# A change to a kernel

A Trainium2 kernel in raw Bass for eight cores. Each change is traced through the code before it is run; then its result is given, and at the end why.

## The inputs

From the reference program:

~~~python
D_MODEL = 1024
BATCH = 1
SEQ = 1024
DEPTH = 1
HG_HEADS = 4
HG_DK = 128
HG_DV = 128
HG_W = HG_HEADS * HG_DK
HG_VW = HG_HEADS * HG_DV
HG_CHUNK = 64
SB_HEADS = 8
SB_DH = 64
SB_W = SB_HEADS * SB_DH
DA_HEADS = 4
DA_DH = 64
DA_DV = 2 * DA_DH
DA_QK = DA_HEADS * 2 * DA_DH
DA_W = DA_HEADS * DA_DV
REL_BUCKETS = 32
REL_MAX_DIST = 128
D_FF = 2816
CONV_W = 3
Q_BLOCK = 128
N_BRANCH = 3
RMS_EPS = 1e-6
IN_SPLITS = (HG_W, HG_W, HG_VW, HG_VW,
             SB_W, SB_W, SB_W,
             DA_QK, DA_QK, DA_W,
             N_BRANCH * D_MODEL)
IN_WIDTH = sum(IN_SPLITS)
kernel_name = 'hybrid_hgrn2_stickbreak_diffattn_block'
_drawn_inputs = setup_inputs
def setup_inputs(seed: int = 0) -> dict:
    key = jax.random.key(seed)
    ks = jax.random.split(key, 18)
    def nrm(k, shape, scale):
        return jax.random.normal(k, shape, jnp.float32) * scale
    ff2 = 2 * D_FF
    return {
        'x': nrm(ks[0], (BATCH, SEQ, D_MODEL), 1.0),
        'attn_norm_w': 1.0 + nrm(ks[1], (DEPTH, D_MODEL), 0.05),
        'w_in': nrm(ks[2], (DEPTH, D_MODEL, IN_WIDTH), D_MODEL ** -0.5),
        'hgrn_lower_bounds': nrm(ks[3], (DEPTH, HG_W), 0.5),
        'hgrn_onorm_w': 1.0 + nrm(ks[4], (DEPTH, HG_DV), 0.05),
        'w_hgrn_out': nrm(ks[5], (DEPTH, HG_VW, D_MODEL), HG_VW ** -0.5),
        'w_sb_out': nrm(ks[6], (DEPTH, SB_W, D_MODEL), SB_W ** -0.5),
        'diff_lambda': nrm(ks[7], (DEPTH, 4, DA_DH), 0.1),
        'diff_onorm_w': 1.0 + nrm(ks[8], (DEPTH, DA_DV), 0.05),
        'w_diff_out': nrm(ks[9], (DEPTH, DA_W, D_MODEL), DA_W ** -0.5),
        'rel_bias': nrm(ks[10], (REL_BUCKETS, DA_HEADS), 0.5),
        'w_out': nrm(ks[11], (DEPTH, D_MODEL, D_MODEL), D_MODEL ** -0.5),
        'ffn_norm_w': 1.0 + nrm(ks[12], (DEPTH, D_MODEL), 0.05),
        'w_up': nrm(ks[13], (DEPTH, D_MODEL, ff2), D_MODEL ** -0.5),
        'conv_w': nrm(ks[14], (DEPTH, CONV_W, ff2), CONV_W ** -0.5),
        'conv_b': nrm(ks[15], (DEPTH, ff2), 0.01),
        'w_down': nrm(ks[16], (DEPTH, D_FF, D_MODEL), D_FF ** -0.5),
        'final_norm_w': 1.0 + nrm(ks[17], (D_MODEL,), 0.05),
    }
def setup_inputs(seed=0):
    import zlib
    import numpy as np
    out = dict(_drawn_inputs(seed))
    spreads = {}
    factors = {'hgrn_onorm_w': 3.697, 'conv_b': 8.0, 'diff_onorm_w': 3.813, 'ffn_norm_w': 3.15}
    for name, (base, spread) in spreads.items():
        noise = np.random.default_rng([zlib.crc32(name.encode()), seed]).standard_normal(out[name].shape)
        drawn = base * np.exp(spread * noise) if base else spread * noise
        out[name] = __import__('jax').numpy.asarray(drawn.astype(out[name].dtype))
    for name, factor in factors.items():
        out[name] = (out[name] * factor).astype(out[name].dtype)
    return out
~~~

## The kernel

This version passes the check below. Parts that the changes do not touch are left out, as marked.

~~~python
from contextlib import ExitStack
import math
import numpy as np
import concourse.bass as bass
from concourse import mybir
F32 = mybir.dt.float32
F32R = mybir.dt.float32r
I32 = mybir.dt.int32
ALU = mybir.AluOpType
ACT = mybir.ActivationFunctionType
AX = mybir.AxisListType
CORES = 8
P = 128
S = 1024
D = 1024
KT = D // P
HALF = 512
NT = S // P
HALO = 2
HALO_ROWS = 32
NQ = P + HALO
OWN = slice(HALO, NQ)
HEADS = 4
DH = 64
BT = 512 // P
LEVELS = 7
STEPS = LEVELS + 1
FT = 2816 // P
# ... lines 29 to 33 left out
QK_SCALE = DH ** -0.5
HG_SCALE = P ** -0.5
LAM_INIT = 0.8 - 0.6 * math.exp(0.0)
BUCKETS, MAX_DIST = 32, 128
# ... lines 38 to 47 left out
OWN_FIRST, OWN_BETWEEN = 4, 3
X_SLOT = (0, 1, 2, 3, 4, 2, 3, 0)
NORMS = (2, 3, 0, 4, 1, 5, 6, 7)
PAST = S - P
ASC = S + 1
DESC = 2 * P - 1
ROW = ASC + DESC
ROW_PART = -(-ROW // ROW_GROUPS)
HG, SB, DA = range(3)
LEFT, RIGHT, BOTH = range(3)
W_IN = {"hq": 0, "hf": 4, "hv": 8, "hg": 12, "sq": 16, "sk": 20, "sv": 24, "dq": 28, "dk": 32, "dv": 36, "gate": 40}
SLOTS, LATE_SLOTS = 4, 3
RAW_SLOTS, W_RAW, K_RAW, V_RAW, A_RAW = 9, 8, 8, 2, 4
BANKS = 4
# ... lines 62 to 79 left out
    for kind, args in mlp_sequence():
        units.append(("up", args[0] + FT * args[1]) if kind == "up" else ("down", args[0]))
    return units
UNITS = make_units()
AT = {u: n for n, u in enumerate(UNITS)}
def own_after(q):
    units = [(kind, u) for kind in "QG" for u in range(4)]
    at = q - OWN_FIRST
# ... lines 88 to 100 left out
    add = lambda kind, args, unit, parts=KT: groups.append((kind, args, AT[unit], parts))
    values = lambda b, w: [add("V", (b, half, i), ("in", W_IN[w] + 2 * (half == RIGHT))) for half, i in value_order(b)]
# ... lines 103 to 106 left out
        for kind, u in own_after(q):
# ... lines 108 to 136 left out
GROUPS = make_groups()
GROUP_AT = {(kind, args): g for g, (kind, args, _, _) in enumerate(GROUPS)}
def last_unit(g, part):
    kind, args, unit, parts = GROUPS[g]
# ... lines 141 to 145 left out
    if kind in ("F", "K"):
# ... lines 147 to 150 left out
def used_events():
    at = {AT["down", f]: ("down_ps", f + 1) for f in range(FT)}
# ... lines 153 to 156 left out
USED = used_events()
# ... lines 158 to 164 left out
LATE = SPLIT_OF[AT["down", 0]]
def before(i):
    size, first = (SLOTS, 0) if i < LATE else (LATE_SLOTS, LATE)
    return SPLITS[i - size] if i - size >= first else None
# ... lines 169 to 172 left out
def count_to(by, engine, i):
    return sum(by(m) == engine for m in range(i + 1))
def is_plain(g):
    kind, args = GROUPS[g][:2]
# ... lines 177 to 190 stand in the diff
    waiting, consumed = [], set()
    def parts_of(*names, together=1):
        out = []
        for first in range(0, len(names), together):
            block = names[first:first + together]
            counts = [1 if name[0] == "down" else GROUPS[GROUP_AT[name]][3] for name in block]
            for part, name in [(part, name) for part in range(counts[0]) for name in block]:
# ... lines 198 to 201 left out
                unit, count = (AT["down", name[1][0]], 1) if down else (GROUPS[g][2], last_unit(g, part))
# ... lines 203 to 205 left out
                at = state["split"]
                if state["part"] - state["hi"] >= HI_GAP and at < len(SPLITS):
                    if state["used"] > (AT["branch", DA, KT // 2 - 1] if before(at) is None else before(at)):
                        steps.append(("hi", at))
                        waiting.append((state["part"] + (LO_LAG if at >= LATE else 0), at))
# ... lines 211 to 218 left out
    def run(parts, between=()):
        between = list(between)
        for n, steps in enumerate(parts):
            while between and between[0][0] <= n:
                order.append(between.pop(0)[1])
            order.extend(steps)
        order.extend(step for _, step in between)
    def wide(steps):
        return [(at if at <= 16 else 16 + (at - 16) // 2 if at <= 112 else at - 48, step) for at, step in steps]
    values = lambda b: parts_of(*[("V", (b, half, i)) for half, i in value_order(b)])
# ... lines 229 to 231 left out
    for q in range(CHUNKS):
# ... lines 233 to 236 left out
        at = lambda n, *steps: [(n, step) for step in steps]
# ... lines 238 to 278 left out
    run(values(SB), wide(
        [(3, ("hg_state", 2)), (20, ("hg_halo", 2)), (20, ("hg_turn", 3))] + levels[:1]
        + levels[1:2] + [(30, ("hg_state", 3))] + levels[2:4] + [(41, ("hg_halo", 3))] + levels[4:]))
    order.append(("sb_setup",))
# ... lines 283 to 290 stand in the diff
    da = [(4, ("da_bias",)), (5, ("da_halo", 0)), (4, ("da_halo_exp",)), (9, ("da_logits", 0, 0)), (3, ("da_halo_norm",)),
          (6, ("da_logits", 0, 1)), (4, ("da_exp", 0)), (6, ("da_halo", 1)), (10, ("da_comb", 0)), (21, ("da_turn", 0))]
# ... lines 293 to 296 left out
    da += [(6, ("da_pv", HEADS - 1)), (6, ("fin", DA, 0)), (8, ("fin_mm", DA)), (6, ("fin", DA, 1))]
# ... lines 298 to 307 left out
    run(parts_of(*[("out", (d,)) for d in range(BANKS, KT)]))
    order.append(("norm2",))
    sequence = mlp_sequence()
    run(parts_of(*sequence[:BANKS], together=2))
    mlp = parts_of(*sequence[BANKS:])
    run(mlp, [(len(mlp) - at, ("up_tail", 2 * FT + n)) for n, at in enumerate((3,))])
    order.append(("norm3",))
    assert not waiting
    return order
# ... lines 317 to 329 stand in the diff
def make_places():
    step_at = {}
    for at, step in enumerate(ORDER):
        step_at[step] = at
    group_end = {}
    for g, (_, _, unit, parts) in enumerate(GROUPS):
# ... lines 336 to 343 left out
    for count, at in ((RAW_SLOTS, lambda i: 0),
                      (W_RAW, lambda i: group_end[SPLITS[LATE - SLOTS + i // 2]]),
                      (K_RAW, lambda i: step_at["da_logits", HEADS - 1, 1]),
                      (V_RAW, lambda i: step_at["da_pv", HEADS - 1]),
                      (A_RAW, lambda i: step_at["evac", GROUP_AT["y", (DA, KT - 1)]])):
# ... lines 349 to 351 left out
    places, issue, last = [], [], 0
    for n in range(len(UNITS)):
        at, slot = min(free)
        free.remove((at, slot))
        last = max(last, at, step_at["norm", 2] if n == SLOTS else step_at["norm", 0] if n == SLOTS + OWN_BETWEEN else 0)
# ... lines 357 to 362 left out
    eng.matmul(out, a_hi, b_hi, start=start, stop=False, skip_group_check=True)
    eng.matmul(out, a_hi, b_lo, start=False, stop=False, skip_group_check=True)
    return eng.matmul(out, a_lo, b_hi, start=False, stop=stop, skip_group_check=True)
def f32(ap):
    return ap.bitcast(F32)
def at_least(eng, sem, value):
    if value > 0:
        eng.wait_ge(sem, value)
# ... lines 371 to 376 left out
v_hi values_out q_hi zeroed
sg_ok abs_ok exp_ok lnf_ok logf_ok tiny_ok scan_ok arg_ok hg_x vrow_ps vrow_ok turned newest_ok
# ... lines 379 to 385 stand in the diff
c0_ok c1_ok silu_ok a_ok a_hi a_lo down_ps sq3_ok mean3_ok ln3_ok r3_ok yw3_ok y3_dve y3_act stored
"""
def program(nc, dram, out):
    with ExitStack() as outer:
# ... lines 390 to 392 left out
        bias_rows = nc.dram_tensor("bias_rows", [HEADS, ROW], F32).ap()
        def sb(ctx, name, shape, dt=F32):
            return ctx.enter_context(nc.sbuf_tensor(name, shape, dt))
        stay = outer
        with ExitStack() as early:
            W = sb(early, "W", [P, SLOTS, 2, KT, P], F32R)
# ... lines 399 to 419 left out
        region_a, region_b = ExitStack(), ExitStack()
# ... lines 421 to 431 left out
        with ExitStack() as hg:
# ... lines 433 to 438 left out
            sg, later = oT[HG], oT[SB][:].rearrange("p h q -> p (h q)")
            q4 = later[:, 0:HEADS * P].rearrange("p (h t) -> p h t", h=HEADS)
            q_halo = later[:, HEADS * P:HEADS * NQ].rearrange("p (h t) -> p h t", h=HEADS)
# ... lines 442 to 444 left out
            levels = sb(hg, "hg_levels", [P, STEPS, P], I32)
            by_head = lambda ap: ap.rearrange("p (h t) -> p h t", h=HEADS)
# ... lines 447 to 463 stand in the diff
        region_a.close()
        da_q = sb(region_a, "da_q", [P, HEADS, 2, NQ], F32R)
        hq = sb(region_a, "da_hq", [P, HEADS, HALO_ROWS])
        bias = sb(region_a, "da_bias", [P, 2, S])
        bias_h = sb(region_a, "da_bias_h", [P, S])
        lg = sb(region_a, "da_lg", [P, 2, S])
        lgh = sb(region_a, "da_lgh", [P, S])
        wT = sb(region_a, "da_wT", [P, NT, NQ])
        wf = sb(region_a, "da_wf", [P, NT, 8])
# ... lines 473 to 504 left out
        ps = [outer.enter_context(nc.psum_tensor(f"ps{i}", [P, 2 * HALF], F32)) for i in range(4)]
        bank = lambda b: ps[b // 2][:, (b % 2) * HALF:(b % 2 + 1) * HALF]
        T0, T1 = ps[2], ps[3]
# ... lines 508 to 510 left out
        g_of = lambda kind, *args: GROUP_AT[kind, args]
        root_at = lambda q: 2 + q if q < RAW_CHUNKS else q % 2
        past_k = g_of("K", DA, 3, 1) + 1
        lead = lambda ap: ap.rearrange("p h q -> p (h q)")
        halves = lambda ap, l: ap.rearrange("p (b two t) -> p b two t", two=2, t=P >> (l + 1))
        xslot = lambda l: (hge[:, 0:HALF], hge[:, HALF:S], logf[:, 0:HALF])[l % 3]
        kq = logf[:, HALF:S]
# ... lines 518 to 533 stand in the diff
            eng.wait_ge(s["zc_dve" if masked else "zc_act"], count)
        def raw_of(n):
            slot = PLACES[n]
            for tiles, count in ((raw, RAW_SLOTS), (raw_w, W_RAW), (raw_k, K_RAW), (raw_v, V_RAW), (raw_a, A_RAW)):
                if slot < count:
                    return tiles[:, slot]
                slot -= count
        def x_of(q):
            return xr[X_SLOT[q]][:]
        def x_loaded(eng, q):
            eng.wait_ge(x_in[X_SLOT[q]], 16 if q < X_SLOTS else 32)
        def raw_loaded(eng, n):
            eng.wait_ge(raw_in[n % IN_FLIGHT], 16 * (n // IN_FLIGHT + 1))
        def split_wait(eng, i):
            engine = lo_by(i)
            eng.wait_ge(s[f"lo_{engine}"], count_to(lo_by, engine, i))
        def out_wait(eng, g):
            count = sum(is_plain(n) == is_plain(g) for n in range(g + 1))
            eng.wait_ge(s["values_out" if is_plain(g) else "evacuated"], count)
        def used_wait(eng, n):
            signal, count = USED[n]
# ... lines 555 to 569 left out
        def _(sp):
# ... lines 571 to 616 left out
            for at, step in enumerate(ORDER):
# ... lines 618 to 631 left out
                elif kind == "da_load":
                    sp.wait_ge(s["done"], past_k)
                    src = bias_rows[0, ASC:ASC + P]
                    src = bass.AP(src.tensor, src.offset, [[1, P], [ROW, HEADS], [1, P]])
# ... lines 636 to 640 left out
                    for r in range(4):
                        src = bias_rows[0, r % 2:r % 2 + PAST]
                        src = bass.AP(src.tensor, src.offset, [[ROW, HEADS], [1, PAST]])
# ... lines 644 to 662 left out
        def _(pool):
            pool.memset(ones[:], 1.0).then_inc(s["ones_ok"], 1)
            def copy(out_ap, in_ap):
                return pool.tensor_scalar(out_ap, in_ap, 1.0, 0.0, ALU.mult, ALU.add)
            def split_hi(n):
                if hi_by(n) == "pool":
                    make_hi(pool, n)
                    copy(ring(n, 0), raw_of(SPLITS[n])).then_inc(s["hi_pool"], 1)
            def split_lo(n):
                if lo_by(n) == "pool":
# ... lines 673 to 678 stand in the diff
                copy(bias[:, u % 2, 0:P], own_bias[:, u]).then_inc(s["pad_ok"], 1)
            for step in ORDER:
                kind, args = step[0], step[1:]
                if kind == "hi":
                    split_hi(args[0])
                elif kind == "lo":
                    split_lo(args[0])
                elif kind == "hg_gate":
# ... lines 687 to 691 left out
                    out_wait(pool, g_of("V", HG, RIGHT, 0))
                    copy(v_own[:], v_plain[:, 0, 0]).then_inc(s["zeroed"], 1)
                elif kind == "hg_diag":
                    pool.wait_ge(s["arg_ok"], HEADS)
                    pool.memset(suffix[:, 0:HALF], 0.0).then_inc(s["zeroed"], 1)
                elif kind == "sb_setup":
# ... lines 698 to 717 stand in the diff
                    pool.memset(bias_h[:, P:S], 0.0).then_inc(s["zeroed"], 1)
                    pool.memset(bias_h[:, 0:P], CAUSAL)
                elif kind == "da_bias":
                    pool.wait_ge(s["halo_in"], 16 * 5)
                    pool.tensor_tensor(bias_h[:, P:S], bias_h[:, P:S], pad[:, P:S], ALU.add).then_inc(s["pad_ok"], 1)
# ... lines 723 to 725 left out
                elif kind == "da_turn":
# ... lines 727 to 729 left out
                    at_least(pool, s["da_pv"], u)
                    copy(wT[:, :, 0:HALO], wf[:, :, u::HEADS]).then_inc(s["halo_put"], 1)
# ... lines 732 to 734 left out
        def _(act):
            act.preload_act_table_set(EXP_LN)
            def split_hi(n):
# ... lines 738 to 743 stand in the diff
                if kind == "V":
                    b, half, i = args
                    act.wait_ge(s["done"], g + 1)
                    if b == SB and (half, i) in ((LEFT, 0), (BOTH, 2)):
                        act.wait_ge(s["state_ps"], 2 if half == LEFT else HEADS)
                    if b == DA and i == 0:
                        act.wait_ge(s["pv_ok"], 2 * NB if half == LEFT else SB_STEPS)
                    cols = value_cols(half)
                    ps_g = ps_g[:, 0:cols.stop - cols.start]
                    if b == SB and i == 0 and half == LEFT:
                        act.wait_ge(s["zeroed"], 2)
                    if b == HG and i < RAW_CHUNKS:
                        act.wait_ge(s["col_ok"], i + 1)
                        act.activation(v_plain[:, i, 0, cols], ps_g, ACT.Identity, scale=column[:, i:i + 1]).then_inc(s["values_out"], 1)
                    elif b != SB:
                        act.activation(v_plain[:, i, 0, cols], ps_g, ACT.Copy).then_inc(s["values_out"], 1)
                    else:
                        act.activation(v[:, i, 0, cols], ps_g, ACT.Copy).then_inc(s["v_hi"], 1)
                elif kind == "K":
                    b, u, h = args
                    act.wait_ge(s["done"], g + 1)
                    cols = slice(HALF * h, HALF * (h + 1))
# ... lines 766 to 772 stand in the diff
                elif kind == "F":
                    u, h = args
                    n = 2 * u + h
                    cols = slice(HALF * h, HALF * (h + 1))
                    act.wait_ge(s["done"], g + 1)
                    at_least(act, s["turned"], u)
                    act.activation(hge[:, cols], ps_g, ACT.Abs).then_inc(s["abs_ok"], 1)
                    act.wait_ge(s["abs_ok"], n + 1)
                    act.activation(hge[:, cols], hge[:, cols], ACT.Exp, scale=-1.0).then_inc(s["exp_ok"], 1)
                    act.wait_ge(s["exp_ok"], n + 1)
                    act.activation(hge[:, cols], hge[:, cols], ACT.Ln, bias=1.0).then_inc(s["lnf_ok"], 1)
                    if h == 1:
                        out_wait(act, g)
                        act.activation(f128[:, u:u + 1], logf[:, P:P + 1], ACT.Exp).then_inc(s["tiny_ok"], 1)
                        act.activation(k128[:, u:u + 1], hge[:, P:P + 1], ACT.Exp, scale=-1.0).then_inc(s["tiny_ok"], 1)
                        act.wait_ge(s["arg_ok"], u + 1)
                        act.activation(key4[:, u], hge[:, 0:P], ACT.Exp)
                        act.activation(hge[:, P:S], hge[:, P:S], ACT.Exp).then_inc(s["hg_x"], 1)
                elif kind == "Q" and args[0] == DA:
# ... lines 792 to 795 left out
                    for h in range(2):
                        rows = slice(DH * h, DH * (h + 1))
                        act.activation(hq[rows, u, HALO * h:HALO * (h + 1)], ps_g[rows, 0:HALO], ACT.Copy,
                                       scale=QK_SCALE).then_inc(s["q_hi"], 1)
# ... lines 800 to 805 left out
            def up(n):
                if n < 2 * FT:
# ... lines 808 to 812 left out
                    act.activation(c[:, f % C_SLOTS, i], bank(g % BANKS)[:, OWN], ACT.Identity, bias=taps[:, 3:4],
                                   scale=taps[:, 2:3]).then_inc(s["c0_ok"], 1)
# ... lines 815 to 819 left out
                if not odd and 0 <= f < FT:
                    act.wait_ge(s["a_ok"], f + 1)
                    act.activation(a_hl[:, f, 0], c[:, f % C_SLOTS, 0], ACT.Copy).then_inc(s["a_hi"], 1)
            def finish(b, part):
                n = 1 if b == HG else 2
                o, sq_b, r = fin_tiles(b)
                if part == 0 and b == HG:
                    act.wait_ge(s["inter_ps"], 1)
                    act.wait_ge(s["step_ps"], STEPS)
                    act.activation(o[:, :, OWN], by_head(bank(6)), ACT.Copy).then_inc(s["o_ok"], 1)
                    act.activation(o[:, :, 0:HALO], bank(7)[:, 2 * P:2 * P + 8].rearrange("p (h t) -> p h t", t=2),
                                   ACT.Copy).then_inc(s["o_ok"], 1)
# ... lines 832 to 840 left out
                for i in range(2):
                    act.activation(r[:, 2 * i:2 * i + 2], bank(4 + i)[:, 0:2 * NQ].rearrange("p (h q) -> p h q", h=2), ACT.Ln,
# ... lines 843 to 870 stand in the diff
                    act.wait_ge(s["pv_ok"], i + 1)
                    for h in range(2):
                        rows, cols = slice(DH * h, DH * (h + 1)), slice(NQ * h, NQ * (h + 1))
                        act.activation(oT[SB][rows, u], bank(7)[rows, cols], ACT.Copy).then_inc(s["so_hi"], 1)
            for step in ORDER:
                kind, args = step[0], step[1:]
                if kind == "hi":
# ... lines 878 to 1007 left out
        def _(dve):
# ... lines 1009 to 1127 left out
            def keep(n):
# ... lines 1129 to 1133 left out
                mask = LEVELS if n == 0 else n - 1
                dve.copy_predicated(score, levels[:, mask:mask + 1].to_broadcast([P, HEADS, P]),
                                    by_head(bank(4 + n % 2))).then_inc(s["keep_ok"], 1)
            def exponent(l):
# ... lines 1138 to 1145 left out
                dve.tensor_tensor(blocks(xslot(l)), cum, cum[:, :, h - 1:h].to_broadcast([P, HALF // (2 * h), 2 * h]),
                                  ALU.subtract).then_inc(s["lev_d"], 1)
# ... lines 1148 to 1150 left out
                dve.tensor_tensor(d[:, :, 1], d[:, :, 1], halves(flat(q4), l)[:, :, 1], ALU.mult).then_inc(s["lev_x"], 1)
            def finish(b, part):
# ... lines 1153 to 1161 left out
                if b == HG:
                    dve.wait_ge(s["sg_ok"], 1)
                    dve.tensor_tensor(r, r, sg[:], ALU.mult).then_inc(s["fin_rg"], 1)
                    dve.wait_ge(s["fin_rg"], 1)
# ... lines 1166 to 1200 stand in the diff
            def negate_max(u):
                dve.wait_ge(s["lg_ok"], 1 + 4 * u + 4)
                dve.tensor_tensor(mx, half_mx[:, 0], half_mx[:, 1], ALU.max).then_inc(s["mx_ok"], 1)
                dve.wait_ge(s["mx_ok"], u + 1)
                dve.tensor_scalar(nm, mx, -1.0, None, ALU.mult).then_inc(s["nm_ok"], 1)
            def difference(u):
# ... lines 1207 to 1210 left out
                dve.tensor_tensor(rl, rs[:, 1:2], neg_lam, ALU.mult).then_inc(s["comb_ok"], 1)
                dve.tensor_scalar(lg[:, 0], lg[:, 0], rs[:, 0:1], None, ALU.mult).then_inc(s["comb_ok"], 1)
# ... lines 1213 to 1351 left out
        def _(pe):
# ... lines 1353 to 1362 left out
            def part_of(g, part):
# ... lines 1364 to 1378 left out
                elif kind == "V":
# ... lines 1380 to 1382 left out
                    rows = key_rows(i) if b == SB else slice(P * i, P * (i + 1))
                    slot = SPLIT_OF[n] % SLOTS
                    tiles = 4 if half == BOTH else 2
                    w_hi, w_lo = (W[:, slot:slot + tiles, w, part] for w in range(2))
# ... lines 1387 to 1414 left out
            def down(f):
                n, last = AT["down", f], f == FT - 1
# ... lines 1417 to 1419 left out
                for half in range(2):
                    cols = slice(HALF * half, HALF * (half + 1))
                    w_hi, w_lo = (flat(ring(n, part))[:, cols] for part in range(2))
                    mm = product(pe, T1[:, cols], a_hl[:, f, 0], a_hl[:, f, 1], w_hi, w_lo, False, last)
                    if half == 1 or last:
                        mm.then_inc(s["down_ps"], 1)
            def split_wait_all(n):
# ... lines 1427 to 1470 stand in the diff
                    pe.wait_ge(s["w_lo"], i + 1)
                    if b == 0:
# ... lines 1473 to 1479 stand in the diff
            for step in ORDER:
                kind, args = step[0], step[1:]
# ... lines 1482 to 1485 left out
                elif kind == "column":
# ... lines 1487 to 1489 left out
                    for i in range(partials(q)):
                        mm = pe.matmul(bank(6 + q)[:, 0:1], sq[:, q, i], ones[:, 0:1], start=i == 0, stop=i == partials(q) - 1,
                                       skip_group_check=True)
# ... lines 1493 to 1501 left out
                elif kind == "rows":
                    pe.wait_ge(s["rows_in"], 64)
                    pe.wait_ge(s["ln_ok"], CHUNKS)
                    for i in range(ROW_GROUPS):
                        rows, count = slice(BUCKETS * i, BUCKETS * (i + 1)), min(ROW - ROW_PART * i, ROW_PART)
# ... lines 1507 to 1595 left out
                elif kind == "da_halo":
                    pe.wait_ge(s["comb_ok"], 4)
                    pe.wait_ge(s["bias_own"], 1)
                    for i in range(NT):
                        mm = pe.matmul(bank(7)[:, 8 * i:8 * (i + 1)], lgh[:, P * i:P * (i + 1)], pick, start=True, stop=True,
                                       skip_group_check=True)
                    mm.then_inc(s["halo_turned"], 1)
                elif kind == "da_logits":
# ... lines 1604 to 1606 left out
                    for q_part, k_part in ((0, 0), (0, 1), (1, 0)):
                        for i in range(2):
                            rows = slice(DH * i, DH * (i + 1))
# ... lines 1610 to 1621 left out
                elif kind == "da_pv":
# ... lines 1623 to 1627 left out
                    if u == 0:
                        out_wait(pe, g_of("V", DA, RIGHT, NT - 1))
                    for j in range(NT):
                        mm = pe.matmul(bank(6)[:, 0:NQ], v_plain[:, j, 0, cols], wT[:, j], start=j == 0, stop=j == NT - 1,
                                       skip_group_check=True)
                    mm.then_inc(s["da_pv"], 1)
                elif kind == "norm2":
# ... lines 1635 to 1639 left out
                    for d in range(KT):
                        pe.matmul(T1[:, P * d:P * (d + 1)], x2[:, d, OWN], ident[:], start=P * d % HALF == 0, stop=False,
                                  skip_group_check=True)
def host_constants():
    i = np.arange(P)
# ... lines 1645 to 1658 stand in the diff
    scaled = np.log(np.maximum(n, 1).astype(np.float32) / exact) / math.log(MAX_DIST / exact)
    large = np.minimum(exact + (scaled * (BUCKETS - exact)).astype(np.int32), BUCKETS - 1)
    bucket = np.where(n < exact, n, large)
    hot = (np.arange(BUCKETS)[:, None] == bucket[None, :]).astype(np.float32)
    row_mask = np.ascontiguousarray(np.broadcast_to(np.where(dist < 0, CAUSAL, 0).astype(np.float32), (HEADS, ROW)))
    level = np.zeros((P, STEPS, P), np.int32)
    for l in range(LEVELS):
        h = P >> (l + 1)
        level[:, l] = (key // (2 * h) == query // (2 * h)) & (key % (2 * h) < h) & (query % (2 * h) >= h)
# ... lines 1668 to 1680 left out
def kernel(**inputs):
# ... lines 1682 to 1689 left out
    weights = np.stack([tiles["branch", u[1]][u[2]] if u[0] == "branch" else tiles[u[0]][u[1]] for u in UNITS])
# ... lines 1691 to 1705 left out
        first = P * core
        earlier = x[:first][::-1]
        rows = np.concatenate([x[first:first + P], earlier, np.zeros((PAST - first, D), x.dtype)])
        own = np.concatenate([rows[P:P + HALO][::-1], rows[:P]])
# ... lines 1710 to 1720 left out
    own = [r.results[core]["out0"] for core in range(CORES)]
    return np.ascontiguousarray(np.concatenate(own))[None]
~~~

## The check

Each version is built for the chip and then run in the instruction-level simulator with its race detector on. The run must end, and the outputs must be finite and agree with the reference within bounds. A version can fail by a data race, a semaphore race, a deadlock, NaN or inf, wrong values, a read of memory that it has not written, or a refusal by the build. The simulator fills memory that was never written with NaN and refuses most reads of bytes that still belong to an earlier tile.

## Change 1, to the kernel above

~~~diff
--- before.py
+++ after.py
@@ -177,14 +177,9 @@
     return (kind == "V" and args[0] != SB) or (kind == "K" and args[0] == SB)
 HI_GROUPS = [g for g, group in enumerate(GROUPS) if group[0] in "VK" and not is_plain(g)]
 def key_rows(j):
-    if j in (0, NT - 1):
-        return slice(P * j, P * (j + 1))
-    first = P + 2 * P * ((j - 1) // 2) + (j - 1) % 2
-    return slice(first, first + 2 * P - 1, 2)
-def tiles_in(k):
-    return len(SB_BLOCKS[k % NB])
-def paired(k):
-    return sum(tiles_in(n) == 2 for n in range(k + 1))
+    return slice(P) if j == 0 else slice(P + j - 1, S, PAST_TILES)
+def chained(k):
+    return sum(n % NB > 0 for n in range(k + 1))
 def make_order():
     order = []
     state = {"split": 0, "used": 0, "part": 0, "hi": 0}
@@ -283,8 +278,8 @@
     run(parts_of(("Q", (SB, 0)), ("K", (SB, 0, 0)), ("K", (SB, 0, 1))))
     for u in range(1, 4):
         run(parts_of(("K", (SB, u, 0)), ("Q", (SB, u)), ("K", (SB, u, 1))),
-            [(at, ("sb", NB * (u - 1) + b)) for b, at in enumerate((2, 6, 11, 17, 21))])
-    run(values(DA), [(at, ("sb", NB * 3 + b)) for b, at in enumerate((5, 14, 23, 31, 39, 46, 52, 58, 64, 70))])
+            [(at, ("sb", NB * (u - 1) + b)) for b, at in enumerate((3, 9, 15, 20))])
+    run(values(DA), [(at, ("sb", NB * 3 + b)) for b, at in enumerate((4, 13, 22, 31, 38, 44, 50, 55, 60, 65))])
     run(parts_of(*[("K", (DA, u, h)) for u in range(4) for h in range(2)]))
     order.append(("da_load",))
     run(parts_of(*[("Q", (DA, u)) for u in range(4)]))
@@ -317,13 +312,14 @@
 HI_GAP = 3
 DA_FIRST, DA_REST = 24, 24
 LO_LAG = 8
-SB_BLOCKS = ((0,), (1, 2), (3, 4), (5, 6), (7,))
-NB = len(SB_BLOCKS)
+NB = NT // 2
 SB_STEPS = HEADS * NB
+PAST_TILES = NT - 1
 MASKED = 2
-TRI, REST, W_EXP, W_LO, PV = 2, 3, 3, 4, 5
+OWN_TRI, OWN_ARG, OWN_REST = 1, 2, 3
+NEAR, W_LAG, PV = 1, 5, 6
 SIG_TILES = ((0, 2 * KT), (2 * KT, 3 * KT))
-NZ, NE, NS, NW = 5, 2, 3, 3
+NZ, NE, NW = 6, 2, 3
 C_SLOTS = 4
 SILU_LAG, A_LAG, A_HI_LAG, A_LO_LAG = 1, 1, 2, 2
 ORDER = make_order()
@@ -379,7 +375,7 @@
 xT_ok state_ps s129_ok s128_ok halo_ps kq_ok step_ps lev_d lev_e lev_x keep_ok
 qe_e qe_ok inter_ps intra_ps o_ok
 fin_sq fin_ss fin_ln fin_r fin_rg fin_o
-mask_ok z_ok zc_dve zc_act cap_ok e_ok l_ok sp_ok both_ok near_ok sp_hi sp_lo tri_ok rest_ok sarg_ok w_ok w_hi w_lo pv_ok so_hi
+mask_ok z_ok zc_dve zc_act cap_ok e_ok l_ok sp_ok half_ok sum_ok near_ok sp_hi sp_lo own_ps own_arg rest_ok past_ps f_ok x_ok w_ok w_hi w_lo pv_ok so_hi
 row_ps row_ok rows_out lam_step flip_ps bias_own pad_ok lg_ps lg_ok mx_ok nm_ok p_ok comb_ok w_ready
 halo_turned halo_copied halo_put da_turned wT_act wT_dve da_pv da_o
 sig_ok m_sum sq2_ok ss2_ok ln2_ok r2_ok h2_ok
@@ -447,17 +443,18 @@
             score = by_head(suffix[:, 0:HALF])
             hg_o = by_head(hge[:, 0:HEADS * NQ])
         q_sb = sb(region_b, "sb_q", [P, 2, NQ])
-        masks = sb(region_b, "sb_masks", [P, 5, P], F32R)
-        negmask = sb(region_b, "sb_negmask", [P, 3, NQ])
+        masks = sb(region_b, "sb_masks", [P, 3, P], F32R)
+        negmask = sb(region_b, "sb_negmask", [P, 2 * MASKED, NQ])
         with ExitStack() as scratch:
             k_sb = sb(scratch, "k_sb", [P, 2, S])
             zc = sb(scratch, "sb_zc", [P, NZ, 2, 2 * NQ])
             e = sb(scratch, "sb_e", [P, NE, 2, 2 * NQ])
-            sp_hl = sb(scratch, "sb_sp", [P, NS, 2, 2 * NQ], F32R)
+            sp_hl = sb(scratch, "sb_sp", [P, 2, 2, 2 * NQ], F32R)
+            far = sb(scratch, "sb_far", [P, 2 * NQ])
             w_hl = sb(scratch, "sb_w", [P, NW, 2, 2, 2 * NQ], F32R)
         with ExitStack() as scratch:
             sb(scratch, "below_masks", [P, 2 * S])
-            mask_raw = sb(scratch, "sb_mask_raw", [P, 5, P])
+            mask_raw = sb(scratch, "sb_mask_raw", [P, 3, P])
         k01 = sb(region_b, "k01", [P, 2, 2, S], F32R)
         k23 = sb(region_b, "k23", [P, 2, 2, S], F32R)
         region_b.close()
@@ -518,16 +515,10 @@
         flat = lambda ap: ap.rearrange("p c t -> p (c t)")
         def ring(i, part):
             return W[:, i % SLOTS, part] if i < LATE else W_late[:, (i - LATE) % LATE_SLOTS, part]
-        def last_use(eng, k):
-            if k % NB < NB - 1:
-                eng.wait_ge(s["rest_ok"], sum(n % NB < NB - 1 for n in range(k + 1)))
-            else:
-                eng.wait_ge(s["tri_ok"], k + 1)
-        def of_tiles(ap, k):
-            return ap[:, 0:tiles_in(k)]
-        def logits(k):
-            n = tiles_in(k)
-            return T0.rearrange("p (h n) -> p h n", h=2)[:, :, 0:n * NQ].rearrange("p h (t q) -> p t h q", t=n)
+        def logits():
+            return T0.rearrange("p (h n) -> p h n", h=2)[:, :, 0:2 * NQ].rearrange("p h (t q) -> p t h q", t=2)
+        def later_tiles(ap, k):
+            return ap[:, 1:2] if k % NB == 0 else ap
         def logits_wait(eng, k):
             masked = k % NB < MASKED
             count = sum((n % NB < MASKED) == masked for n in range(k + 1))
@@ -673,6 +664,10 @@
                     hi_wait(pool, n)
                     pool.tensor_tensor(ring(n, 1), raw_of(SPLITS[n]), f32(ring(n, 0)),
                                        ALU.subtract).then_inc(s["lo_pool"], 1)
+            def split_sums(at, sums, count):
+                copy(sp_hl[:, at, 0], sums).then_inc(s["sp_hi"], 1)
+                pool.wait_ge(s["sp_hi"], count)
+                pool.tensor_tensor(sp_hl[:, at, 1], sums, f32(sp_hl[:, at, 0]), ALU.subtract).then_inc(s["sp_lo"], 1)
             def head_bias(u):
                 pool.wait_ge(s["head_in%d" % (u % 2)], 16 * (u // 2 + 1))
                 pool.tensor_tensor(bias[:, u % 2, P:S], bias[:, u % 2, P:S], pad[:, P:S], ALU.add)
@@ -698,20 +693,22 @@
                     pool.wait_ge(s["fin_o"], 1)
                     pool.wait_ge(s["sb_const_in"], 32)
                     copy(masks[:], mask_raw[:]).then_inc(s["mask_ok"], 1)
-                elif kind == "sb":
+                elif kind == "sb" and args[0] < SB_STEPS:
                     k = args[0]
-                    if k < SB_STEPS:
-                        pool.wait_ge(s["sp_ok"], k + 1)
-                        total = e[:, k % NE, tiles_in(k) - 1]
-                        if tiles_in(k) == 2:
-                            pool.tensor_tensor(total, total, e[:, k % NE, 0], ALU.add).then_inc(s["both_ok"], 1)
-                            pool.wait_ge(s["both_ok"], paired(k))
-                        if k >= NS:
-                            last_use(pool, k - NS)
-                        copy(sp_hl[:, k % NS, 0], total).then_inc(s["sp_hi"], 1)
-                        pool.wait_ge(s["sp_hi"], k + 1)
-                        pool.tensor_tensor(sp_hl[:, k % NS, 1], total, f32(sp_hl[:, k % NS, 0]),
-                                           ALU.subtract).then_inc(s["sp_lo"], 1)
+                    u, b = divmod(k, NB)
+                    e_k, e_before = e[:, k % NE], e[:, (k - 1) % NE]
+                    pool.wait_ge(s["sp_ok"], k + 1)
+                    if b == 0:
+                        at_least(pool, s["rest_ok"], u)
+                        split_sums(0, e_k[:, 0], 2 * u + 1)
+                    else:
+                        pool.tensor_tensor(e_k[:, 0], e_k[:, 0], e_before[:, 1], ALU.add).then_inc(s["half_ok"], 1)
+                        pool.wait_ge(s["half_ok"], chained(k))
+                        pool.tensor_tensor(e_k[:, 1], e_k[:, 1], e_k[:, 0], ALU.add).then_inc(s["sum_ok"], 1)
+                    if b == NB - 1:
+                        pool.wait_ge(s["sum_ok"], chained(k))
+                        at_least(pool, s["past_ps"], u)
+                        split_sums(1, e_k[:, 1], 2 * u + 2)
                 elif kind == "da_load":
                     pool.wait_ge(s["done"], past_k)
                     pool.memset(hq[:], 0.0)
@@ -738,6 +735,26 @@
                 if hi_by(n) == "act":
                     make_hi(act, n)
                     act.activation(ring(n, 0), raw_of(SPLITS[n]), ACT.Copy).then_inc(s["hi_act"], 1)
+            def keys_out(u, h, ps_g):
+                past = k_sb[:, u % 2, P:S].rearrange("p (j n) -> p n j", j=PAST_TILES)
+                if h == 0:
+                    act.activation(k_sb[:, u % 2, 0:P], ps_g[:, 0:P], ACT.Copy)
+                first = 0 if h == 0 else HALF - P
+                last = first + (HALF - P if h == 0 else HALF)
+                at = first
+                while at < last:
+                    n, j = divmod(at, PAST_TILES)
+                    whole = (last - at) // PAST_TILES if j == 0 else 0
+                    src = ps_g[:, at + P - HALF * h:]
+                    if whole:
+                        out = act.activation(past[:, n:n + whole], src[:, 0:whole * PAST_TILES].rearrange("p (n j) -> p n j", j=PAST_TILES),
+                                             ACT.Copy)
+                        at += whole * PAST_TILES
+                    else:
+                        count = min(PAST_TILES - j, last - at)
+                        out = act.activation(past[:, n, j:j + count], src[:, 0:count], ACT.Copy)
+                        at += count
+                return out
             def evacuate(g):
                 kind, args = GROUPS[g][:2]
                 ps_g = bank(g % BANKS)
@@ -766,7 +783,7 @@
                     if b == SB:
                         act.wait_ge(s["fin_o"], 1)
                         at_least(act, s["z_ok"], NB * (u - 1))
-                        act.activation(k_sb[:, u % 2, cols], ps_g, ACT.Copy).then_inc(s["values_out"], 1)
+                        keys_out(u, h, ps_g).then_inc(s["values_out"], 1)
                     else:
                         act.wait_ge(s["pv_ok"], SB_STEPS)
                         act.activation(keys(u)[:, 0, cols], ps_g, ACT.Copy).then_inc(s["v_hi"], 1)
@@ -843,28 +860,36 @@
                                    bias=eps, scale=1.0 / P).then_inc(s["fin_ln"], 1)
                 act.wait_ge(s["fin_ln"], 2 * n)
                 act.activation(r, r, ACT.Exp, scale=-0.5).then_inc(s["fin_r"], 1)
+            def weights(n):
+                act.wait_ge(s["near_ok"], n + 1)
+                if n % NB == 0:
+                    act.wait_ge(s["own_arg"], n // NB + 1)
+                act.activation(zc[:, n % NZ], zc[:, n % NZ], ACT.Exp).then_inc(s["x_ok"], 1)
             def stick(k):
                 if k < SB_STEPS and k % NB >= MASKED:
                     act.wait_ge(s["z_ok"], k + 1)
                     at_least(act, s["w_lo"], k - NZ + 1)
-                    out = of_tiles(zc[:, k % NZ], k).rearrange("p t (h q) -> p t h q", h=2)
-                    act.activation(out, logits(k), ACT.Copy).then_inc(s["zc_act"], 1)
-                i = k - W_EXP
-                if 0 <= i < SB_STEPS:
-                    act.wait_ge(s["sarg_ok"], i + 1)
-                    w = of_tiles(zc[:, i % NZ], i)
-                    act.activation(w, w, ACT.Exp).then_inc(s["w_ok"], 1)
-                if k < SB_STEPS:
-                    act.wait_ge(s["cap_ok"], k + 1)
-                    e_k = of_tiles(e[:, k % NE], k)
-                    act.activation(e_k, e_k, ACT.Exp).then_inc(s["e_ok"], 1)
-                    act.wait_ge(s["e_ok"], k + 1)
-                    act.activation(e_k, e_k, ACT.Ln, bias=1.0).then_inc(s["l_ok"], 1)
-                i = k - W_EXP
+                    out = zc[:, k % NZ].rearrange("p t (h q) -> p t h q", h=2)
+                    act.activation(out, logits(), ACT.Copy).then_inc(s["zc_act"], 1)
+                i = k - W_LAG
                 if 0 <= i < SB_STEPS:
                     act.wait_ge(s["w_ok"], i + 1)
                     at_least(act, s["pv_ok"], i - NW + 1)
-                    act.activation(of_tiles(w_hl[:, i % NW, 0], i), w, ACT.Copy).then_inc(s["w_hi"], 1)
+                    act.activation(w_hl[:, i % NW, 0], zc[:, i % NZ], ACT.Copy).then_inc(s["w_hi"], 1)
+                if k < SB_STEPS:
+                    act.wait_ge(s["cap_ok"], k + 1)
+                    act.activation(e[:, k % NE], e[:, k % NE], ACT.Exp).then_inc(s["e_ok"], 1)
+                    act.wait_ge(s["e_ok"], k + 1)
+                    act.activation(e[:, k % NE], e[:, k % NE], ACT.Ln, bias=1.0).then_inc(s["l_ok"], 1)
+                if k % NB == OWN_ARG and k < SB_STEPS:
+                    weights(k - OWN_ARG)
+                if 0 <= k - NEAR < SB_STEPS and (k - NEAR) % NB:
+                    weights(k - NEAR)
+                if k % NB == 0 and 0 < k <= SB_STEPS:
+                    u = k // NB - 1
+                    act.wait_ge(s["past_ps"], u + 1)
+                    at_least(act, s["w_ok"], NB * u)
+                    act.activation(far[:], bank(6)[:, 0:2 * NQ], ACT.Exp, scale=-1.0).then_inc(s["f_ok"], 1)
                 i = k - PV
                 if i >= 0 and i % NB == NB - 1:
                     u = i // NB
@@ -1166,35 +1191,42 @@
                 onorm = hg_onorm if b == HG else da_onorm
                 dve.scalar_tensor_tensor(out=oT[b][:], in0=o, scalar=onorm, in1=r, op0=ALU.mult, op1=ALU.mult).then_inc(s["fin_o"], 1)
             def stick(k):
+                u, b = divmod(k, NB)
+                i = k - W_LAG
+                if 0 <= i < SB_STEPS:
+                    dve.wait_ge(s["x_ok"], i + 1)
+                    dve.wait_ge(s["f_ok"], i // NB + 1)
+                    w = later_tiles(zc[:, i % NZ], i)
+                    others = far[:].rearrange("p (o n) -> p o n", o=1).to_broadcast([P, 1 if i % NB == 0 else 2, 2 * NQ])
+                    dve.tensor_tensor(w, w, others, ALU.mult).then_inc(s["w_ok"], 1)
+                if b == OWN_ARG and k < SB_STEPS:
+                    own = zc[:, (k - OWN_ARG) % NZ, 0]
+                    dve.wait_ge(s["own_ps"], u + 1)
+                    dve.tensor_tensor(own, own, bank(6)[:, 0:2 * NQ], ALU.subtract).then_inc(s["own_arg"], 1)
                 if k < SB_STEPS:
-                    z, e_k = of_tiles(zc[:, k % NZ], k), of_tiles(e[:, k % NE], k)
-                    if k % NB < MASKED:
+                    z, e_k, n = zc[:, k % NZ], e[:, k % NE], k - NE
+                    if b < MASKED:
                         dve.wait_ge(s["z_ok"], k + 1)
                         dve.wait_ge(s["sb_const_in"], 32)
                         at_least(dve, s["w_lo"], k - NZ + 1)
-                        n = tiles_in(k)
-                        mask = negmask[:, k % NB:k % NB + n].rearrange("p t (o q) -> p t o q", o=1).to_broadcast([P, n, 2, NQ])
-                        dve.tensor_tensor(z.rearrange("p t (h q) -> p t h q", h=2), logits(k), mask, ALU.add).then_inc(s["zc_dve"], 1)
+                        mask = negmask[:, 2 * b:2 * b + 2].rearrange("p t (o q) -> p t o q", o=1).to_broadcast([P, 2, 2, NQ])
+                        dve.tensor_tensor(z.rearrange("p t (h q) -> p t h q", h=2), logits(), mask, ALU.add).then_inc(s["zc_dve"], 1)
                     logits_wait(dve, k)
-                    at_least(dve, s["sp_lo"], k - NE + 1)
-                    at_least(dve, s["near_ok"], paired(k - NE))
+                    if n >= 0:
+                        dve.wait_ge(s["near_ok"], n + 1)
+                        at_least(dve, s["sum_ok"], chained(n + 1))
+                        dve.wait_ge(s["sp_lo"], 2 * (n // NB) + (2 if n % NB == NB - 1 else 1))
                     dve.tensor_scalar(e_k, z, EXP_CAP, None, ALU.min).then_inc(s["cap_ok"], 1)
-                i = k - TRI + 1
-                if 0 <= i < SB_STEPS and tiles_in(i) == 2:
-                    dve.wait_ge(s["both_ok"], paired(i))
-                    dve.tensor_tensor(zc[:, i % NZ], zc[:, i % NZ], e[:, i % NE], ALU.subtract).then_inc(s["near_ok"], 1)
-                i = k - TRI
+                i = k - NEAR
                 if 0 <= i < SB_STEPS:
-                    dve.wait_ge(s["tri_ok"], i + 1)
-                    at_least(dve, s["near_ok"], paired(i))
-                    z_i = of_tiles(zc[:, i % NZ], i)
-                    later = bank(6)[:, 0:2 * NQ].rearrange("p (o n) -> p o n", o=1).to_broadcast([P, tiles_in(i), 2 * NQ])
-                    dve.tensor_tensor(z_i, z_i, later, ALU.subtract).then_inc(s["sarg_ok"], 1)
-                i = k - W_LO
+                    dve.wait_ge(s["sp_ok"], i + 1)
+                    at_least(dve, s["sum_ok"], chained(i))
+                    z_i, e_i = later_tiles(zc[:, i % NZ], i), later_tiles(e[:, i % NE], i)
+                    dve.tensor_tensor(z_i, z_i, e_i, ALU.subtract).then_inc(s["near_ok"], 1)
+                i = k - W_LAG
                 if 0 <= i < SB_STEPS:
                     dve.wait_ge(s["w_hi"], i + 1)
-                    hi, lo = (of_tiles(w_hl[:, i % NW, part], i) for part in range(2))
-                    dve.tensor_tensor(lo, of_tiles(zc[:, i % NZ], i), f32(hi), ALU.subtract).then_inc(s["w_lo"], 1)
+                    dve.tensor_tensor(w_hl[:, i % NW, 1], zc[:, i % NZ], f32(w_hl[:, i % NW, 0]), ALU.subtract).then_inc(s["w_lo"], 1)
                 if k < SB_STEPS:
                     dve.wait_ge(s["l_ok"], k + 1)
                     dve.tensor_tensor(e_k, e_k, z, ALU.max).then_inc(s["sp_ok"], 1)
@@ -1427,44 +1459,41 @@
                 for k in ({n, n - 1} if n else {n}):
                     split_wait(pe, k)
             def stick(k):
+                u, b = divmod(k, NB)
+                later = bank(6)[:, 0:2 * NQ]
+                def sums(mask, at, start, stop):
+                    for part in range(2):
+                        mm = pe.matmul(later, masks[:, mask], sp_hl[:, at, part], start=start and part == 0, stop=stop and part == 1,
+                                       skip_group_check=True)
+                    return mm
                 if k < SB_STEPS:
-                    u, b = divmod(k, NB)
                     if b == 0:
                         out_wait(pe, g_of("Q", SB, u))
-                        out_wait(pe, g_of("K", SB, u, 0))
-                    if b == NB // 2:
                         out_wait(pe, g_of("K", SB, u, 1))
                     if k == 0:
                         pe.wait_ge(s["fin_ln"], 2)
                         pe.wait_ge(s["mask_ok"], 1)
                     else:
                         logits_wait(pe, k - 1)
-                    for n, j in enumerate(SB_BLOCKS[b]):
+                    for n in range(2):
+                        j = 2 * b + n
                         for h in range(2):
                             rows = slice(DH * h, DH * (h + 1))
-                            mm = pe.matmul(bank(4 + h)[:, NQ * n:NQ * (n + 1)], k_sb[rows, u % 2, key_rows(j)], q_sb[rows, u % 2],
+                            mm = pe.matmul(bank(4 + h)[:, NQ * n:NQ * (n + 1)], k_sb[rows, u % 2, P * j:P * (j + 1)], q_sb[rows, u % 2],
                                            start=True, stop=True, skip_group_check=True)
                     mm.then_inc(s["z_ok"], 1)
-                later = bank(6)[:, 0:2 * NQ]
-                i = k - REST
-                if 0 <= i < SB_STEPS and i % NB < NB - 1:
-                    pe.wait_ge(s["sarg_ok"], i + 1)
-                    for part in range(2):
-                        mm = pe.matmul(later, masks[:, 1 if i % NB == 0 else 3], sp_hl[:, i % NS, part], start=False, stop=False,
-                                       skip_group_check=True)
-                    mm.then_inc(s["rest_ok"], 1)
-                i = k - TRI
-                if 0 <= i < SB_STEPS:
-                    b = i % NB
-                    pe.wait_ge(s["sp_lo"], i + 1)
-                    if i == 0:
+                if b == 0 and 0 < k <= SB_STEPS:
+                    pe.wait_ge(s["sp_lo"], 2 * u)
+                    sums(2, 1, False, True).then_inc(s["past_ps"], 1)
+                if b == OWN_TRI and k < SB_STEPS:
+                    pe.wait_ge(s["sp_lo"], 2 * u + 1)
+                    if u == 0:
                         pe.wait_ge(s["o_ok"], 3)
-                    if b == 0:
-                        at_least(pe, s["sarg_ok"], i)
-                    for part in range(2):
-                        mm = pe.matmul(later, masks[:, (0, 2, 2, 2, 4)[b]], sp_hl[:, i % NS, part], start=b == 0 and part == 0,
-                                       stop=b == NB - 1 and part == 1, skip_group_check=True)
-                    mm.then_inc(s["tri_ok"], 1)
+                    at_least(pe, s["f_ok"], u)
+                    sums(0, 0, True, False).then_inc(s["own_ps"], 1)
+                if b == OWN_REST and k < SB_STEPS:
+                    pe.wait_ge(s["own_arg"], u + 1)
+                    sums(1, 0, False, False).then_inc(s["rest_ok"], 1)
                 i = k - PV
                 if i >= 0:
                     u, b = divmod(i, NB)
@@ -1473,7 +1502,8 @@
                         at_least(pe, s["so_hi"], 2 * u)
                         out_wait(pe, g_of("V", SB, *((BOTH, NT - 1) if u < 2 else (RIGHT, 1))))
                     cols = slice(P * u, P * (u + 1))
-                    for n, j in enumerate(SB_BLOCKS[b]):
+                    for n in range(2):
+                        j = 2 * b + n
                         mm = product(pe, bank(7)[:, 0:2 * NQ], v[:, j, 0, cols], v[:, j, 1, cols], w_hl[:, i % NW, 0, n],
                                      w_hl[:, i % NW, 1, n], j == 0, j == NT - 1)
                     mm.then_inc(s["pv_ok"], 1)
@@ -1645,14 +1675,13 @@
     key, query = i[:, None], i[None, :]
     eye = np.eye(P, dtype=np.float32)
     own = (key >= query).astype(np.float32)
-    past = (key <= query).astype(np.float32)
     strict = (key < query).astype(np.float32)
-    neg = np.zeros((P, 3, NQ), np.float32)
+    neg = np.zeros((P, 2 * MASKED, NQ), np.float32)
     neg[:, 0, 0:HALO] = NEG
     neg[:, 0, HALO:] = np.where(key >= query, NEG, 0)
     neg[0, 1, 0:HALO] = NEG
     neg[0, 2, 0] = NEG
-    sb = np.stack([own, 1 - own, strict, 1 - strict, past], axis=1).astype(np.float32)
+    sb = np.stack([own, 1 - own, strict], axis=1).astype(np.float32)
     dist = np.concatenate([np.arange(-1, S), np.arange(P - 1, -P, -1)])
     n = np.maximum(dist, 0)
     exact = BUCKETS // 2
~~~

### Trace

1. Hunks in order.
   - `key_rows` becomes a stride-7 slice; `chained(k)` replaces `paired`.
   - `make_order` places 16 + 6 `sb` steps (k = 0..21).
   - Constants: NB 4, SB_STEPS 16, W_LAG 5, PV 6, NZ 6.
   - Semaphores `half_ok sum_ok own_ps own_arg past_ps f_ok x_ok` are added; `both_ok tri_ok sarg_ok` go.
   - Tiles: `masks` 3, `negmask` 4, `zc` 6 slots, `sp_hl` 2, new `far`.
   - `logits`, `later_tiles` replace the ragged helpers.
   - Pool gets `split_sums` and a running sum in `e`.
   - ACT gets `keys_out`, `weights` and a `far` exponential.
   - DVE, PE `stick` are rewritten on banks 4 to 7; host masks follow.

2. Key layout. `slice(P + j - 1, S, 7)` gives 128 rows for j=1 (128..1017) and for j=7 (134..1023). So past key 7n+j-1 sits on partition n of tile j. `keys_out` must match. At h=0, `first`=0, `last`=384: whole = 54 writes n 0..53, then at=378 gives n=54, j=0, count 6. At h=1, at=384: n=54, j=6, count 1, source column 0; at=385: n=55, whole = 511//7 = 73, ending at n=127 and at=896. All 1024 columns are written once, and `past` has k_sb offset P + 128j + n, which is what PE reads as `P * j:P * (j + 1)`. V rows use the same `key_rows`, so K and V agree.

3. Mathematics. Weight = exp(z minus the inclusive sum over nearer keys). Own block: mask 0 (`key >= query`) gives the inclusive sum for ascending own keys. Bank 6 then adds mask 1 (`1 - own`), making the own total, and mask 2 (`strict`) over the past totals, making all keys on lower partitions. The chain in `e` gives the inclusive sum within a partition over tiles 1..j. Their product is exp(z - e) times `far` = exp(-bank6). Block 0 multiplies only tile 1 through `later_tiles`; tile 0 uses `own_arg`. Both exponents are at most about 0, so nothing overflows.

4. Masks. Halo queries must skip past key 0 (both) and key 1 (query 0). Key 0 is tile 1 partition 0, key 1 is tile 2 partition 0: `neg[0, 1, 0:HALO]` and `neg[0, 2, 0]`. These use negmask indices 1 and 2, blocks 0 and 1, which are exactly the `MASKED` ones. Index 3 stays zero. Correct.

5. Pool chain. Step k=2 reads `e_before[:, 1]`, which Pool wrote at k=1, with no direct wait. Is it ordered? Pool waits `sp_ok` 3; DVE issues that after waiting `sum_ok` chained(1)=1 before its cap at k=2. So the sum of k-1 is complete, and the same holds at k=3 with chained(2)=2. At k=1 the operand comes from DVE under `sp_ok`. The in-step hazard closes on `half_ok`.

6. Reuse of `e` (two slots). DVE cap at k=5 overwrites e of n=3: waits `near_ok` 4, `sum_ok` chained(4)=3, `sp_lo` 2. Readers of n=3 are near, Pool's own sum and the second `split_sums`; all are covered. At k=3, n=1: `sum_ok` chained(2)=2 covers Pool's step 2 reading slot 1. At k=2, n=0: `sp_lo` 1. Near for i waits `sum_ok` chained(i), so Pool has finished updating that slot.

7. Bank 6. At k=1 PE waits `sp_lo` 1 and `o_ok` 3, starts the group; DVE reads at k=2 after `own_ps`; PE adds at k=3 after `own_arg`; at k=4 PE adds strict after `sp_lo` 2; ACT reads after `past_ps` 1; at k=5 the next start waits `f_ok` 1. Every engine change has a wait, so the PSUM collision that the Trainium skill warns of on one bank and quadrant does not arise. Only the first part of own_tri has start true, so the has_written bits accumulate as that skill describes. `sp_hl[0]` waits `rest_ok` u and `sp_hl[1]` waits `past_ps` u before rewriting.

8. ACT counts. `weights` runs 0 and 1 at k=2, 2 at k=3, 3 at k=4, skips at k=5, 4 and 5 at k=6, and 15 at k=16. So `x_ok` counts in index order and totals 16. At k=16 `past_ps` 4 needs `sp_lo` 8, Pool's step 15. DVE's multiply of i=4u comes at k=4u+5 after `f_ok` u+1. `far` is overwritten only after `w_ok` reaches NB*u, the previous head's last multiply, which DVE does first in that step.

9. Slots. `zc` slot k%6 held k-6; the writer waits `w_lo` k-5, which is its last reader. `w_hl` slot: `pv_ok` i-2 covers i-3, issued at PE step i+3, before ACT's step i+5. PV of i=15 is at k=21, the last scheduled step. Bank 7's restart waits `so_hi` 2u, copied by ACT at step 4u+5, one step before PE needs it.

10. Deadlock inside a step. DVE: multiply, own_arg, cap, near, then `w_hi` wait, then `l_ok`. ACT: logits copy, `w_hi` (waits `w_ok`), cap, Exp/Ln, `weights`, `far`. ACT's `w_hi` needs only DVE's first action; DVE's `w_hi` wait precedes nothing ACT needed before it. No cycle.

11. Deadlock across groups. The DA V LEFT 0 evacuation on ACT waits `pv_ok` 2*NB = 8, that is i=7 at PE step 13, which now lies inside `values(DA)` at part 13. Could ACT block at about part 8 and starve PE? PE step 13 needs `logits_wait` of 12 (DVE), `sp_lo` 7 (Pool step 12), `f_ok` 3 (ACT step 12) and `w_lo` 8 (DVE step 12), all placed at part 4. Parts 8 to 12 reuse the weights of the same LEFT unit, so on the printed lines PE arrives. RIGHT waits 16, met at part 65. The exact evacuation position is left out.

12. Space and aliasing. Per partition: zc +2080, sp_hl -2080, far +1040, masks -1024, negmask +520, a net 536 bytes at the scratch peak; the total cannot be formed. `mask_raw` starts after 8192 bytes, over `zc`; PE waits `mask_ok` before the first logits, so `zc` is written later. k01/k23 cover scratch; K DA waits `pv_ok` 16, which follows every reader including `far`.

13. Operands. DVE takes one PSUM input in `own_arg`; Pool touches only SBUF; ACT reads PSUM with 3-D patterns. The K completion mark sits on the last of several activations in ACT's strict FIFO queue, and PE waits K half 1. Left-out uses of removed names cannot be seen.

14. Weighing. No fault emerged. The riskiest accesses are Pool's unguarded read of `e_before[:, 1]`, closed by `at_least(dve, s["sum_ok"], chained(n + 1))`, and the `pv_ok` 8 wait, closed by step 12's early work. Residual risk is in unseen space and hidden ordering. The version is expected to pass.

Verdict before the run: it passes the check (chance of passing: 77 in 100).

### Result

The version passed the check. It also gave the right result on a Trainium2 chip.

## Why change 1 passed

A near version deadlocked:

~~~text
DeadlockException: Deadlock detected!
simulate(): machine quiescent with 54 timeline(s) still parked — deadlock:
  core 0 I-1137: parked on SemWait { wait: SyncWait { sync_type: semaphore, id: 181, ant_name: Some("near_ok"), wait_mode: sem_ge_imm, wait_value: Some(2), wait_reg: None }, receive_overhead_ns: 8 }
  core 0 I-169: parked on SemWait { wait: SyncWait { sync_type: semaphore, id: 108, ant_name: Some("lo_pool"), wait_mode: sem_ge_imm, wait_value: Some(14), wait_reg: None }, receive_overhead_ns: 0 }
[cut]
~~~

From that version to this one:

~~~diff
--- before.py
+++ after.py
@@ -867,8 +867,4 @@
                 act.activation(zc[:, n % NZ], zc[:, n % NZ], ACT.Exp).then_inc(s["x_ok"], 1)
             def stick(k):
-                if k % NB == OWN_ARG and k < SB_STEPS:
-                    weights(k - OWN_ARG)
-                if 0 <= k - NEAR < SB_STEPS and (k - NEAR) % NB:
-                    weights(k - NEAR)
                 if k < SB_STEPS and k % NB >= MASKED:
                     act.wait_ge(s["z_ok"], k + 1)
@@ -886,4 +882,8 @@
                     act.wait_ge(s["e_ok"], k + 1)
                     act.activation(e[:, k % NE], e[:, k % NE], ACT.Ln, bias=1.0).then_inc(s["l_ok"], 1)
+                if k % NB == OWN_ARG and k < SB_STEPS:
+                    weights(k - OWN_ARG)
+                if 0 <= k - NEAR < SB_STEPS and (k - NEAR) % NB:
+                    weights(k - NEAR)
                 if k % NB == 0 and 0 < k <= SB_STEPS:
                     u = k // NB - 1
~~~

The easiest break is the order inside ACT's `stick`. At k=2, `weights(0)` needs `near_ok` 1 and `own_arg` 1; then `weights(1)` waits `near_ok` 2. DVE increments that in its own step 2, for i = 1, but only after the cap, and before the cap stands `logits_wait(dve, k)`. Block 2 is not below `MASKED`, so that wait is `zc_act` 1, which ACT's logits copy of step 2 supplies.

Here the copy, under `if k < SB_STEPS and k % NB >= MASKED:`, stands ahead of both `weights` calls, so DVE reaches the near subtraction and ACT's wait is met. DVE issues near before waiting on `w_hi`, so no other edge turns back.

In the near version the calls head `stick`. ACT waits for `near_ok` 2, DVE for `zc_act` 1, and ACT holds the copy behind its wait. The message shows a park on `near_ok` at value 2, exactly that wait; the DVE partner is read from the code, as no printed line names it. The `lo_pool` 14 park is likely a consequence. The rule comes from the code: each engine meets its waits in program order, so a wait placed before the increment its producer depends on never ends.

The trace in hindsight. The forecast was right. Step 10 decided it, but it did not follow the wait that mattered: it lists `weights` after the logits copy and never traces `near_ok` back through `logits_wait` to `zc_act`. It has one false phrase, "ACT's w_hi needs only DVE's first action": that copy also waits `at_least(act, s["pv_ok"], i - NW + 1)`, a PE count for index k-8, issued at PE step k-2, so the conclusion stands.

The other counts hold on recount, the 536 bytes and the 22 steps among them. Step 11 rested on left-out evacuation positions and a guess about reused weights; the pass settles that no deadlock arises there. It also settles step 12's unformed space total and step 13's doubt about removed names.

To carry over. When a software-pipelined step is reordered, follow each same-step wait on one engine back through the other engine's earlier waits in that step, and check that the increment they need stands before the wait on the first engine.
